# A change to a kernel

A Trainium2 kernel in Tile. Each change is traced through the code before it is run; then its result is given, and at the end why.

## The inputs

From the reference program:

~~~python
D_MODEL = 1024
BATCH = 1
SEQ = 512
DEPTH = 2
ATTN_HEADS = 16
ATTN_KV_HEADS = 4
ATTN_GROUP = ATTN_HEADS // ATTN_KV_HEADS
ATTN_HEAD_DIM = 64
ATTN_Q_DIM = ATTN_HEADS * ATTN_HEAD_DIM
ATTN_KV_DIM = ATTN_KV_HEADS * ATTN_HEAD_DIM
ATTN_IN_DIM = ATTN_Q_DIM + 2 * ATTN_KV_DIM
WINDOW = 128
ATTN_BLOCK = 128
ROPE_DIM = ATTN_HEAD_DIM // 4
ROPE_THETA = 500000.0
GDN_QK_HEADS = 8
GDN_V_HEADS = 16
GDN_HEAD_K = 128
GDN_HEAD_V = 128
GDN_CONV = 4
GDN_CHUNK = 64
GDN_KEY_DIM = GDN_QK_HEADS * GDN_HEAD_K
GDN_VAL_DIM = GDN_V_HEADS * GDN_HEAD_V
GDN_QKV_DIM = 2 * GDN_KEY_DIM + GDN_VAL_DIM
GDN_IN_DIM = GDN_QKV_DIM + GDN_VAL_DIM + 2 * GDN_V_HEADS
D_FF = 3 * D_MODEL
FFN_CONV = 3
N_ATTN_LAYERS = (DEPTH + 1) // 2
N_GDN_LAYERS = DEPTH // 2
EPS = 1e-6
kernel_name = "hybrid_swa_sink_gdn_convffn"
~~~

The reference program's inputs, by name, type and shape:

~~~text
x: float32 [1, 512, 1024]
positions: int32 [1, 512]
mixer_norm: float32 [2, 1024]
ffn_norm: float32 [2, 1024]
attn_w_in: float32 [1, 1024, 1536]
attn_q_gain: float32 [1, 64]
attn_k_gain: float32 [1, 64]
attn_sinks: float32 [1, 16]
attn_w_out: float32 [1, 1024, 1024]
gdn_w_in: float32 [1, 1024, 6176]
gdn_conv: float32 [1, 4, 4096]
gdn_a_log: float32 [1, 16]
gdn_dt_bias: float32 [1, 16]
gdn_norm: float32 [1, 128]
gdn_w_out: float32 [1, 2048, 1024]
ffn_w_up: float32 [2, 1024, 6144]
ffn_conv: float32 [2, 3, 3072]
ffn_conv_b: float32 [2, 3072]
ffn_w_down: float32 [2, 3072, 1024]
~~~

## The kernel

This version passes the check below. Parts that the changes do not touch are left out, as marked.

~~~python
import heapq
from contextlib import ExitStack
import numpy as np
import concourse.bass as bass
import concourse.tile as tile
from concourse import bacc, mybir
from concourse.bass_utils import run_bass_kernel_spmd
F32 = mybir.dt.float32
F32R = mybir.dt.float32r
I32 = mybir.dt.int32
AF = mybir.ActivationFunctionType
ALU = mybir.AluOpType
AX = mybir.AxisListType
P = 128
T = 512
NB = 4
D = 1024
KT = 8
EPS = 1e-6
def layout(x, positions, mixer_norm, ffn_norm, attn_w_in, attn_q_gain, attn_k_gain, attn_sinks,
           attn_w_out, gdn_w_in, gdn_conv, gdn_a_log, gdn_dt_bias, gdn_norm, gdn_w_out,
           ffn_w_up, ffn_conv, ffn_conv_b, ffn_w_down):
    c = np.ascontiguousarray
    a = {}
    a["xT"] = c(x[0].T.reshape(KT, P, T))
# ... lines 26 to 34 left out
    w = attn_w_in[0]
    w = np.concatenate([w[:, 1024:1280], w[:, :512], w[:, 1280:], w[:, 512:1024]], axis=1)
    a["win"] = c(w.reshape(2, 4, P, 6, 256).transpose(3, 0, 2, 1, 4)).reshape(6, 2, P, 1024)
    wo = attn_w_out[0].reshape(2, 2, 4, 64, D).transpose(0, 2, 1, 3, 4).reshape(KT, P, KT, P)
    a["wout"] = c(wo.reshape(2, 4, P, KT, P).transpose(0, 3, 2, 1, 4)).reshape(2, KT, P, 512)
    a["rows"] = c(np.concatenate([attn_q_gain[0], attn_k_gain[0], attn_sinks[0]]))
    a["pos"] = c(positions[0].reshape(NB, P).T)
    a["freq"] = (500000.0 ** (-np.arange(0, 16, 2, dtype=np.float64) / 16)).astype(np.float32)
    i, j = np.arange(P)[:, None], np.arange(2 * P)[None]
    a["band"] = np.where((i + P - j >= 0) & (i + P - j < P), 0.0, -1e30).astype(np.float32)
    a["cols"] = c(np.concatenate(cols, axis=1))
    w = gdn_w_in[0].reshape(KT, P, -1).transpose(1, 0, 2)
    a["gin"] = c(w[:, :, :6144].reshape(P, KT, 48, P).transpose(2, 0, 1, 3)).reshape(48, P, 1024)
    a["gba"] = c(w[:, :, 6144:]).reshape(P, KT * 32)
    a["gout"] = c(gdn_w_out[0].reshape(4, 4, P, 4, 2, P).transpose(0, 3, 2, 4, 1, 5)).reshape(4, 4, P, 1024)
    a["grow"] = c(np.concatenate([gdn_a_log[0], gdn_dt_bias[0]]))
    a["tri"] = c(np.triu(np.ones((P, P), np.float32)))
    a["low"] = np.where(np.arange(P)[None] < np.arange(P)[:, None], -1e30, 0.0).astype(np.float32)
    a["ident"] = np.eye(P, dtype=np.float32)
    r = np.arange(P)
    sel = [(r // 16 == n) for n in range(NB)] + [(r < 64) & (r % 16 == h) for h in range(16)]
    a["sel"] = c(np.stack(sel, axis=1).astype(np.float32))
    return a
C_MIX, C_FFN, C_FCONV, C_GCONV, C_GN, C_FB, C_END = 0, 16, 32, 176, 304, 305, 353
class Builder:
    def __init__(self, tc, ctx, ins, out):
        self.tc, self.nc, self.ins, self.out = tc, tc.nc, ins, out
        pool = lambda name, bufs, **kw: ctx.enter_context(tc.tile_pool(name=name, bufs=bufs, **kw))
        self.const = pool("const", 1)
        self.wp = pool("wp", 3)
        self.big = pool("big", 36)
        self.tmp = pool("tmp", 8)
        self.small = pool("small", 3)
        self.gx = pool("gx", 1)
        self.ps = pool("ps", 8, space=bass.MemoryType.PSUM)
        self.aux = tc.nc.sync
        self.queue, self.now, self.seq = [], 0, 0
        self.dram = pool("dram", 1, space=bass.MemoryType.DRAM)
        nc = self.nc
        self.cols = self.const.tile([P, C_END], F32, name="cols")
        self.ident = self.const.tile([P, P], F32, name="ident")
        self.ones = self.const.tile([P, 1], F32, name="ones")
        nc.vector.memset(self.ones, 1.0)
    def spawn(self, gen, delay=0):
        self.seq += 1
        heapq.heappush(self.queue, (self.now + delay, self.seq, gen))
    def pump(self, w=1):
        self.now += w
        while self.queue and self.queue[0][0] <= self.now:
            gen = heapq.heappop(self.queue)[2]
            try:
                self.spawn(gen, next(gen) or 1)
            except StopIteration:
                pass
    def until(self, done):
        while not done():
            assert self.queue
            self.pump()
    def drain(self):
        while self.queue:
            self.pump()
    def psum(self):
        return self.ps.tile([P, 512], F32, tag="ps", name="ps")
    def t2(self, dt=F32):
        return self.tmp.tile([P, T], dt, tag="t2", name="t2")
    def a2(self, dt=F32R):
        return self.big.tile([P, T], dt, tag="a2", name="a2")
    def col(self, i):
        return self.cols[:, i:i + 1]
    def weight(self, src, cols=1024, parts=1):
        nc = self.nc
        raw = self.wp.tile([P, 1024], F32, tag="raw", name="raw")
        hi = self.wp.tile([P, 1024], F32R, tag="whi", name="whi")
        lo = self.wp.tile([P, 1024], F32R, tag="wlo", name="wlo")
        w = cols // parts
        for i in range(parts):
            s = slice(i * w, (i + 1) * w)
            nc.sync.dma_start(raw[:, s], src[:, s])
            nc.scalar.copy(hi[:, s], raw[:, s])
            nc.vector.tensor_tensor(lo[:, s], raw[:, s], hi[:, s].bitcast(F32), op=ALU.subtract)
        return hi, lo
    def split(self, src, hi, lo):
        nc = self.nc
        nc.scalar.copy(hi, src)
        nc.vector.tensor_tensor(lo, src, hi.bitcast(F32), op=ALU.subtract)
    def mm3(self, ps, w, x, first, last):
        mm = self.nc.tensor.matmul
        mm(ps, w[0], x[0], start=first, stop=False)
        mm(ps, w[0], x[1], start=False, stop=False)
        mm(ps, w[1], x[0], start=False, stop=last)
    def dense(self, ps, hi, lo, x, n=KT, w=P, grain=2):
        for k in range(n):
            s = slice(k * w, (k + 1) * w)
            self.mm3(ps, (hi[:, s], lo[:, s]), x[k], k == 0, k == n - 1)
            if k % grain == grain - 1:
                self.pump(grain / 2)
    def rsqrt(self, y, x, n):
        nc = self.nc
        t = self.small.tile([P, 64], F32, tag="nt", name="nt")[:, :n]
        nc.vector.tensor_scalar(t.bitcast(I32), x.bitcast(I32), 1, None, op0=ALU.logical_shift_right)
        nc.vector.tensor_scalar(y.bitcast(I32), t.bitcast(I32), -1.0, float(0x5F3759DF), op0=ALU.mult, op1=ALU.add)
        nc.vector.tensor_scalar(x, x, -0.5, None, op0=ALU.mult)
        for _ in range(3):
            nc.vector.tensor_tensor(t, y, y, op=ALU.mult)
            nc.vector.tensor_tensor(t, t, x, op=ALU.mult)
            nc.vector.scalar_tensor_tensor(y, t, 1.5, y, op0=ALU.add, op1=ALU.mult)
    def norm_tile(self, h, m, gain):
        self.norm_square(h, m)
        self.norm_split(h, m, gain)
    def norm_square(self, h, m):
        nc = self.nc
        if m == 0:
            self.acc = self.t2()
            nc.scalar.activation(self.acc, h, AF.Square)
        else:
            sq = self.t2()
            nc.scalar.activation(sq, h, AF.Square)
            nc.vector.tensor_tensor(self.acc, self.acc, sq, op=ALU.add)
    def norm_split(self, h, m, gain):
        nc = self.nc
        if m == 0:
            self.u = []
        hi, lo = self.a2(), self.a2()
        g = self.col(gain + m)
        nc.scalar.activation(hi, h, AF.Copy, scale=g)
        nc.vector.scalar_tensor_tensor(lo, h, g, hi.bitcast(F32), op0=ALU.mult, op1=ALU.subtract)
        self.u.append((hi, lo))
    def norm_end(self, wait=2):
# ... lines 163 to 166 left out
        for t in range(NB):
            nc.tensor.matmul(ps[:, t:t + 1], acc[:, t * P:(t + 1) * P], self.ones, start=True, stop=True)
        v = self.small.tile([P, NB], F32, tag="rv", name="rv")
        nc.vector.tensor_scalar(v, ps[:, :NB], 1.0 / D, EPS, op0=ALU.mult, op1=ALU.add)
        r = self.small.tile([P, NB], F32, tag="rc", name="rc")
# ... lines 172 to 174 left out
        for t in range(NB):
            nc.tensor.matmul(pb[:, t * P:(t + 1) * P], r[:, t:t + 1].to_broadcast([P, P]), self.ident,
                             start=True, stop=True)
        bc = self.tmp.tile([P, T], F32, tag="rbc", name="rbc", bufs=1)
        nc.scalar.copy(bc, pb)
        self.rc, self.bc = r, bc
    def normalise(self, h, m, gain):
        nc = self.nc
        t = self.t2()
        nc.vector.tensor_tensor(t, h, self.bc, op=ALU.mult)
        hi, lo = self.a2(), self.a2()
        g = self.col(gain + m)
        nc.scalar.activation(hi, t, AF.Copy, scale=g)
        nc.vector.scalar_tensor_tensor(lo, t, g, hi.bitcast(F32), op0=ALU.mult, op1=ALU.subtract)
        self.u.append((hi, lo))
    def ffn(self, l, h, after):
        nc = self.nc
        u = self.u
        for third in range(3):
            act = []
            for j in range(third * 8, third * 8 + 8):
                gu = []
                for b in range(2):
                    hi, lo = self.weight(self.ins["up"][l, j, b])
                    ps = self.psum()
                    self.dense(ps, hi, lo, u)
# ... lines 201 to 204 left out
                nc.vector.tensor_tensor(g, gu[0], self.bc, op=ALU.mult)
                nc.scalar.activation(y, g, AF.Identity, bias=self.col(C_FB + l * 24 + j), scale=self.col(cw + 2))
                nc.vector.scalar_tensor_tensor(y[:, 1:], g[:, :T - 1], self.col(cw + 1), y[:, 1:], op0=ALU.mult, op1=ALU.add)
                nc.vector.scalar_tensor_tensor(y[:, 2:], g[:, :T - 2], self.col(cw), y[:, 2:], op0=ALU.mult, op1=ALU.add)
# ... lines 209 to 211 left out
                nc.vector.tensor_tensor(t, t, y, op=ALU.mult)
                hi, lo = self.a2(), self.a2()
                self.split(t, hi, lo)
                act.append((hi, lo))
# ... lines 216 to 222 left out
    def rope(self):
        nc = self.nc
        n = NB * 8
        V = nc.vector
        new = lambda: self.ax.tile([P, n], F32, tag="ra", name="ra", bufs=10)
        pos = self.ax.tile([P, NB], I32, name="pos", bufs=1)
        nc.sync.dma_start(pos, self.ins["pos"])
        fr = self.ax.tile([P, 8], F32, name="fr", bufs=1)
        nc.sync.dma_start(fr, self.ins["freq"].partition_broadcast(P))
        pf = self.ax.tile([P, NB], F32, name="pf", bufs=1)
# ... lines 233 to 240 left out
        c3 = float(np.float32(tp - c1 - c2))
        def nearest(x, scale):
            o = new()
            V.tensor_scalar(o, x, scale, magic, op0=ALU.mult, op1=ALU.add)
            V.tensor_scalar(o, o, -magic, None, op0=ALU.add)
            return o
        def wrap(r, k):
            for cc in (c1, c2, c3):
                V.scalar_tensor_tensor(r, k, -cc, r, op0=ALU.mult, op1=ALU.add)
# ... lines 250 to 264 left out
        A = nearest(ang, 1.0 / 4096)
        B = new()
# ... lines 267 to 273 left out
        V.tensor_tensor(B, B, r0, op=ALU.add)
        V.tensor_tensor(B, B, r1, op=ALU.add)
        wrap(B, nearest(B, 1.0 / tp))
        C = new()
# ... lines 278 to 280 left out
        self.cc = self.ax.tile([P, NB, 2, 8], F32, name="cc", bufs=1)
        self.sn = self.ax.tile([P, NB, 2, 8], F32, name="sn", bufs=1)
# ... lines 283 to 290 left out
    def attn_setup(self):
        nc = self.nc
        rows = self.ax.tile([P, 144], F32, name="rows", bufs=1)
        nc.sync.dma_start(rows, self.ins["rows"].partition_broadcast(P))
        self.rows = rows
        self.gcol = self.ax.tile([P, 2], F32, name="gcol", bufs=1)
# ... lines 297 to 301 left out
        self.band = self.ax.tile([P, 2 * P], F32, name="band", bufs=1)
        nc.sync.dma_start(self.band, self.ins["band"])
        self.rope()
    def qk_norm(self, pss, dst, gain):
        nc = self.nc
        V = nc.vector
        th = lambda t: t.rearrange("p (t h) -> p t h", h=4)
        ss = self.small.tile([P, 64], F32, tag="ss", name="ss")[:, :16]
        f = self.small.tile([P, 64], F32, tag="ss2", name="ss2")[:, :16]
        r2 = self.small.tile([P, NB], F32, tag="r2", name="r2")
        rt = self.rc.unsqueeze(2).broadcast_to([P, NB, 4])
        V.tensor_tensor(r2, self.rc, self.rc, op=ALU.mult)
# ... lines 314 to 322 left out
        V.tensor_tensor(th(ss), th(ss), r2.unsqueeze(2).broadcast_to([P, NB, 4]), op=ALU.mult)
        V.tensor_scalar(ss, ss, EPS, None, op0=ALU.add)
        self.rsqrt(f, ss, 16)
        V.tensor_tensor(th(f), th(f), rt, op=ALU.mult)
        g = self.rows[:, gain:gain + 16].unsqueeze(1).unsqueeze(1).broadcast_to([P, 2, 4, 16])
        for i in range(2):
# ... lines 329 to 335 left out
            tm = self.ax.tile([P, 2, 4, 16], F32, tag="rt", name="rt", bufs=2)
# ... lines 337 to 345 left out
    def attn(self, h, after):
# ... lines 347 to 350 left out
        self.ax = stack.enter_context(self.tc.tile_pool(name="ax", bufs=2))
        kT = [at.tile([P, T], F32, tag="a2", name="a2") for _ in range(4)]
        v = self.ax.tile([P, NB, 256], F32, tag="v", name="v", bufs=1)
        qT, ao, ready = {}, {}, set()
        def post(c, pss):
            while self.bc is None:
                yield 0.5
            if c == 3:
                for t in range(NB):
                    nc.scalar.activation(v[:, t], pss[t // 2][:, (t % 2) * 256:(t % 2) * 256 + 256], AF.Copy, scale=self.rc[:, t:t + 1])
                ready.add("v")
                return
            qn = self.ax.tile([P, 2, 8, 64], F32, tag="qn", name="qn", bufs=2)
            self.qk_norm(pss, qn, 64 if c == 0 else 0)
            qv = qn.rearrange("p i (t h) d -> p (i t) h d", h=4)
            if c == 0:
                kd = self.ax.tile([P, NB, 4, 2, 64], F32, tag="kd", name="kd", bufs=1)
                for i in range(2):
                    (nc.scalar.copy if i else nc.vector.tensor_copy)(kd[:, :, :, i], qv)
            yield 8 if c == 0 else 6
            dst = kT if c == 0 else [at.tile([P, T], F32, tag="a2", name="a2") for _ in range(2)]
            for i, x in enumerate(dst):
                pt = self.psum()
                for t in range(NB):
                    a = kd[:, t, i] if c == 0 else qv[:, t, 2 * i:2 * i + 2]
                    nc.tensor.transpose(pt[:, t * P:(t + 1) * P], a.rearrange("p h d -> p (h d)"), self.ident)
                nc.scalar.activation(x, pt, AF.Copy, scale=self.gcol[:, (c == 0):(c == 0) + 1])
                yield 1
            if c:
# ... lines 380 to 382 left out
        def lane(i):
            sc, pT = {}, {}
            for x in range(NB + 2):
                if x >= 2:
# ... lines 387 to 389 left out
                    if n == 0:
                        ao[i] = [(self.a2(), self.a2()) for _ in range(4)]
                    po = self.psum()
                    both = [pT.pop((n, j)) for j in range(2)]
                    for b in range(len(both[0])):
                        for j in range(2):
                            self.attn_values(n, 2 * i + j, both[j], v, po, b)
                    for g in range(4):
                        s = slice(n * P, (n + 1) * P)
# ... lines 399 to 414 left out
        def lanes():
            for i in range(2):
                yield from lane(i)
        for c in range(6):
            W = self.W0 if c == 0 else [self.weight(self.ins["win"][c, kp]) for kp in range(2)]
# ... lines 420 to 434 left out
        for i in range(2):
            self.until(lambda: ("o", i) in ready)
            for m in range(KT):
                hi, lo = self.weight(self.ins["wout"][i, m], 512)
                ps = self.psum()
                self.dense(ps, hi, lo, ao[i], 4, grain=1)
# ... lines 441 to 444 left out
    def attn_scores(self, n, kv, qT, kT):
        nc = self.nc
        W = P if n == 0 else 2 * P
        k0 = 0 if n == 0 else (n - 1) * P
        sc = self.ax.tile([P, 4, 2 * P], F32, tag="sc", name="sc", bufs=4)
        mx = self.small.tile([P, 4], F32, tag="mx", name="mx")
        nm = self.small.tile([P, 4], F32, tag="nm", name="nm")
        sm = self.small.tile([P, 4], F32, tag="sm", name="sm")
        es = self.small.tile([P, 4], F32, tag="es", name="es")
        sink = self.rows[:, 128 + kv * 4:128 + kv * 4 + 4]
        pss = [self.psum(), self.psum()]
        for g in range(4):
            r = slice((g % 2) * 64, (g % 2) * 64 + 64)
            nc.tensor.matmul(pss[g % 2][:, (g // 2) * W:(g // 2) * W + W], qT[g // 2][r, n * P:(n + 1) * P],
                             kT[r, k0:k0 + W], start=True, stop=True)
        for g in range(4):
            nc.vector.tensor_tensor_reduce(sc[:, g, :W], pss[g % 2][:, (g // 2) * W:(g // 2) * W + W],
                                           self.band[:, 2 * P - W:], 1.0, sink[:, g:g + 1], ALU.add, ALU.max, mx[:, g:g + 1])
        nc.vector.tensor_scalar(nm, mx, -1.0, None, op0=ALU.mult)
        nc.vector.tensor_tensor(es, sink, mx, op=ALU.subtract)
        nc.scalar.activation(es, es, AF.Exp)
        for g in range(4):
            nc.scalar.activation(sc[:, g, :W], sc[:, g, :W], AF.Exp, bias=nm[:, g:g + 1], accum_out=sm[:, g:g + 1])
        nc.vector.tensor_tensor(sm, sm, es, op=ALU.add)
        nc.vector.reciprocal(sm, sm)
        for g in range(4):
            (nc.gpsimd if g % 2 else nc.vector).tensor_scalar(sc[:, g, :W], sc[:, g, :W], sm[:, g:g + 1], None, op0=ALU.mult)
        return sc
    def attn_turn(self, n, sc):
        nc = self.nc
        out = []
        for b in range(1 if n == 0 else 2):
            pt = self.psum()
            for g in range(4):
                nc.tensor.transpose(pt[:, g * P:(g + 1) * P], sc[:, g, b * P:(b + 1) * P], self.ident)
            pT = self.ax.tile([P, T], F32, tag="pT", name="pT", bufs=6)
            nc.scalar.copy(pT, pt)
            out.append(pT)
        return out
    def attn_values(self, n, kv, pT, v, po, b):
        j, last = kv % 2, len(pT) - 1
        blk = n - last + b
        self.nc.tensor.matmul(po[j * 64:j * 64 + 64, :], v[:, blk, kv * 64:kv * 64 + 64], pT[b], start=b == 0, stop=b == last,
                              skip_group_check=True)
    def in_tile(self, j, u):
        hi, lo = self.weight(self.ins["gin"][j])
        ps = self.psum()
        self.dense(ps, hi, lo, u, grain=1)
        return ps
    def conv(self, j, ps, dst, raw=False):
        nc = self.nc
        g = ps
        if raw:
            g = self.t2()
            nc.vector.tensor_tensor(g, ps, self.bc, op=ALU.mult)
        cw = C_GCONV + j * 4
        nc.scalar.activation(dst, g, AF.Copy, scale=self.col(cw + 3))
        for i in range(1, 4):
            nc.vector.scalar_tensor_tensor(dst[:, i:], g[:, :T - i], self.col(cw + 3 - i), dst[:, i:], op0=ALU.mult, op1=ALU.add)
        nc.scalar.activation(dst, dst, AF.Silu)
    def turn(self, src):
        pt = self.psum()
        for n in range(NB):
            s = slice(n * P, (n + 1) * P)
            self.nc.tensor.transpose(pt[:, s], src[:, s], self.ident)
        return pt
    def hub(self, name, h=16):
        return self.gx.tile([P, NB, h], F32, name=name, bufs=1)
    def gates(self, u, ready):
        nc, gx = self.nc, self.gx
        V = nc.vector
        flat = lambda t: t.rearrange("p n h -> p (n h)")
        tri = gx.tile([P, P], F32, name="tri")
        low = gx.tile([P, P], F32, name="low")
        sel = gx.tile([P, 20], F32, name="sel")
        full = gx.tile([P, P], F32, name="full")
        grow = gx.tile([P, 32], F32, name="grow")
        self.aux.dma_start(tri, self.ins["tri"])
        self.aux.dma_start(low, self.ins["low"])
        self.aux.dma_start(sel, self.ins["sel"])
        self.aux.dma_start(grow, self.ins["grow"].partition_broadcast(P))
        V.memset(full, 1.0)
        self.lowr, self.identr = gx.tile([P, P], F32R, name="lowr"), gx.tile([P, P], F32R, name="identr")
        self.selr = gx.tile([P, 16], F32R, name="selr")
        nc.scalar.copy(self.lowr, low)
        nc.scalar.copy(self.identr, self.ident)
        nc.scalar.copy(self.selr, sel[:, 4:])
        hi, lo = self.weight(self.ins["gba"], 256)
        ps = self.psum()
        for k in range(KT):
            s = slice(k * 32, (k + 1) * 32)
            self.mm3(ps[:32], (hi[:, s], lo[:, s]), u[k], k == 0, k == KT - 1)
        ba = self.t2()
        V.tensor_tensor(ba[:32], ps[:32], self.bc[:32], op=ALU.mult)
        yield 2
        pt = self.psum()
        for t in range(NB):
            nc.tensor.transpose(pt[:, t * 32:(t + 1) * 32], ba[:32, t * P:(t + 1) * P], self.ident[:32, :32])
        pv = pt[:, :128].rearrange("p (n c) -> p n c", c=32)
        self.beta, x = self.hub("beta"), self.hub("gx")
        beta = self.beta
        V.tensor_scalar(beta, pv[:, :, 0:16], -1.0, 87.0, op0=ALU.mult, op1=ALU.min)
        V.tensor_tensor(x, pv[:, :, 16:32], grow[:, 16:32].unsqueeze(1).broadcast_to([P, NB, 16]), op=ALU.add)
        nc.scalar.activation(beta, beta, AF.Exp)
        V.tensor_scalar(beta, beta, 1.0, None, op0=ALU.add)
        V.reciprocal(beta, beta)
        ea = gx.tile([P, 16], F32, name="ea")
        nc.scalar.activation(ea, grow[:, 0:16], AF.Exp)
        e, q, s2 = self.hub("ge"), self.hub("gq"), self.hub("gs2")
        V.scalar_tensor_tensor(e, x, -1.0, x, op0=ALU.mult, op1=ALU.max)
        nc.scalar.activation(e, e, AF.Exp, scale=-1.0)
        V.tensor_scalar(q, e, 2.0, None, op0=ALU.add)
        V.reciprocal(q, q)
        V.tensor_tensor(e, e, q, op=ALU.mult)
        V.tensor_tensor(s2, e, e, op=ALU.mult)
        V.tensor_scalar(q, s2, 1.0 / 15, None, op0=ALU.mult)
        yield 2
        for d in (13, 11, 9, 7, 5, 3):
            V.scalar_tensor_tensor(q, q, 1.0 / d, s2, op0=ALU.add, op1=ALU.mult)
        V.scalar_tensor_tensor(q, q, 1.0, e, op0=ALU.add, op1=ALU.mult)
        V.tensor_scalar(x, x, 0.0, None, op0=ALU.max)
        V.scalar_tensor_tensor(x, q, 2.0, x, op0=ALU.mult, op1=ALU.add)
        V.scalar_tensor_tensor(x, x, -1.0, ea.unsqueeze(1).broadcast_to([P, NB, 16]), op0=ALU.mult, op1=ALU.mult)
        yield 2
        ps = self.psum()
        nc.tensor.matmul(ps[:, 0:64], tri, flat(x), start=True, stop=True)
        nc.tensor.matmul(ps[:, 64:128], full, flat(x), start=True, stop=True)
        both = gx.tile([P, 2, NB, 16], F32, name="both")
        self.gc, self.e1 = both[:, 0], both[:, 1]
        self.e2, self.egl = self.hub("e2"), self.hub("egl")
        pf = ps[:, :128].rearrange("p (i n h) -> p i n h", i=2, n=NB)
        V.tensor_copy(self.gc, pf[:, 0])
        V.tensor_tensor(self.e2, pf[:, 1], self.gc, op=ALU.subtract)
        nc.scalar.activation(self.e1, self.gc, AF.Exp)
        nc.scalar.activation(self.e2, self.e2, AF.Exp)
        nc.scalar.activation(self.egl, pf[:, 1], AF.Exp)
        yield 2
        pt = self.psum()
        nc.tensor.transpose(pt[:, 0:P], both.rearrange("p i n h -> p (i n h)"), self.ident)
        bt = gx.tile([P, P], F32, name="bt")
        V.tensor_copy(bt, pt[:, 0:P])
        self.rows2 = [self.a2().rearrange("p (n c) -> p n c", n=NB) for _ in range(2)]
        hi, lo = self.rows2
        for n in range(NB):
            nc.scalar.activation(hi[:, n], bt, AF.Copy, scale=sel[:, n:n + 1])
            V.scalar_tensor_tensor(lo[:, n], bt, sel[:, n:n + 1], hi[:, n].bitcast(F32), op0=ALU.mult, op1=ALU.subtract)
        self.ngc = self.hub("ngc")
        V.tensor_scalar(self.ngc, self.gc, -1.0, None, op0=ALU.mult)
        self.rowd = self.dram.tile([2, NB, 16, P], F32, name="rowd")
        self.aux.dma_start(self.rowd.rearrange("i n h c -> (i n h) c"), bt)
        ready.add("gates")
    def inv_norm(self, ss, name):
        r = self.hub(name, 8)
        self.nc.vector.tensor_scalar(ss, ss, EPS, None, op0=ALU.add)
        self.rsqrt(r.rearrange("p n h -> p (n h)"), ss.rearrange("p n h -> p (n h)"), 32)
        return r
    def gdn(self, h, hd, stack, after):
        nc, gx = self.nc, self.gx
        V = nc.vector
        dram = lambda nm, sh: self.dram.tile(sh, F32, name=nm)
        four = lambda t: t.rearrange("p (n c) -> p n c", n=NB)
        ready = set()
        u, self.u = self.u, []
        d = self.d = {nm: dram(nm + "d", [8, P, 2, NB, P]) for nm in ("v", "z", "D")}
        d["kt"] = dram("ktd", [8, P, T])
# ... lines 610 to 612 left out
        kT, qT = self.kT, self.qT = [], []
        ss = {"k": self.hub("ssk", 8), "q": self.hub("ssq", 8)}
        self.ssk, self.ssq = ss["k"], ss["q"]
        def post_qk(nm, j, ps):
            x = self.a2(F32)
            (kT if nm == "k" else qT).append(x)
            self.conv(j + (8 if nm == "k" else 0), ps, x, nm == "k")
            yield 7 if nm == "k" else 10
            pt = self.turn(x)
            if nm == "k":
                t = self.t2()
                nc.scalar.copy(t, pt)
                nc.scalar.dma_start(d["kt"][j], t)
            junk = self.t2()
# ... lines 627 to 630 left out
        def post_v(hh, ps):
            x = self.t2()
            self.conv(16 + hh, ps, x)
            yield 7
            pt = self.turn(x)
            vb = self.t2()
            for n in range(NB):
                s = slice(n * P, (n + 1) * P)
                nc.scalar.activation(vb[:, s], pt[:, s], AF.Copy, scale=self.beta[:, n, hh:hh + 1])
            nc.scalar.dma_start(d["v"][hh // 2, :, hh % 2], four(vb))
            ready.add(("v", hh))
# ... lines 642 to 649 left out
        st = ExitStack()
        sp = st.enter_context(self.tc.tile_pool(name="sp", bufs=1, reuse_waits="tile"))
        sy = ExitStack()
        xp = sy.enter_context(self.tc.tile_pool(name="xp", bufs=1, side="right", reuse_waits="tile"))
        X = xp.tile([P, 2, 32, 32], F32, name="X")
        self.spawn(self.decays(sp, X, ready))
        self.spawn(self.solve(xp, X, ready))
        outs = {}
        def enter():
            if "systems" in ready and "rx" not in ready:
                ready.add("rx")
                st.close()
                rx = st.enter_context(self.tc.tile_pool(name="rx", bufs=2, reuse_waits="tile"))
                self.spawn(self.recur(rx, ready, outs))
        count = {"z": 0, "q": 0, "v": 0}
        self.live, self.started = 26, 0
        def tile_in(nm):
            j = count[nm]
            count[nm] += 1
            if nm == "q":
                self.live += 1
                assert self.live <= 36
                self.spawn(post_qk("q", j, self.in_tile(j, un)))
            elif nm == "v":
                self.spawn(post_v(j, self.in_tile(16 + j, un)))
            else:
                ps = self.in_tile(32 + j, un)
                z = self.t2()
                nc.scalar.copy(z, ps)
                nc.scalar.dma_start(d["z"][j // 2, :, j % 2], four(z))
            enter()
# ... lines 681 to 685 left out
        def part(ps, m, W, q, ks):
            hi, lo = W
            for k in ks:
                s = slice((m % 2 * 4 + k) * P, (m % 2 * 4 + k + 1) * P)
                self.mm3(ps, (hi[:, s], lo[:, s]), outs[4 * q + k], k == 0, k == 3)
                self.pump(0.5)
        def end(ps, m, q):
            V.tensor_tensor(hp[m], hp[m], ps, op=ALU.add)
            if q == 3:
                after(m, hp[m])
        rest, r, g = "qvv" * 6, 0, 0
        while r < len(rest) or g < 12:
            q = g // 4
            if r < len(rest) and (r < 3 * self.started or not have(4 * q + 4)):
                tile_in(rest[r])
                r += 1
                if r == len(rest):
                    self.live -= 16
            elif have(4 * q + 4):
                if g == 0:
# ... lines 706 to 709 left out
                W = self.weight(self.ins["gout"][q, g % 4])
# ... lines 711 to 715 left out
                if g % 4 == 0:
                    self.live -= 8
            else:
                self.pump(0.5)
        self.until(lambda: have(14))
        begun = []
        for m in range(4):
            if m % 2 == 0:
                W = self.weight(self.ins["gout"][3, m // 2])
# ... lines 725 to 728 left out
        for m in range(KT):
# ... lines 730 to 732 left out
            else:
                if m % 2 == 0:
                    W = self.weight(self.ins["gout"][3, m // 2])
# ... lines 736 to 740 left out
    def decays(self, sp, X, ready):
        nc = self.nc
        V = nc.vector
        d, gc = self.d, None
        while "gates" not in ready or ("k", 7) not in ready:
            yield 1
        gc = self.gc
        self.rk = rk = self.inv_norm(self.ssk, "rk")
        pair = lambda t: t.unsqueeze(3).broadcast_to([P, NB, 8, 2])
        heads = lambda t: t.rearrange("p n (k j) -> p n k j", j=2)
        self.nbk, self.ca, self.ck = nbk, ca, ck = self.hub("nbk"), self.hub("ca"), self.hub("ck")
        V.tensor_tensor(heads(nbk), heads(self.beta), pair(rk), op=ALU.mult)
        V.tensor_scalar(nbk, nbk, -1.0, None, op0=ALU.mult)
        V.tensor_tensor(ca, nbk, self.e1, op=ALU.mult)
        V.tensor_tensor(heads(ck), heads(self.e2), pair(rk), op=ALU.mult)
        yield 3
        pt = self.psum()
        nc.tensor.transpose(pt[:64, 0:P], nbk.rearrange("p n h -> p (n h)"), self.ident)
        bt = self.gx.tile([64, P], F32, name="bt2")
        V.tensor_copy(bt, pt[:64, 0:P])
        for m in range(2):
            self.aux.dma_start(d["bk"][m].rearrange("h n c -> n h c"), bt[:, m * 64:m * 64 + 64])
        low4 = self.lowr.unsqueeze(1).broadcast_to([P, NB, P])
        for hk in range(8):
            kk = self.psum()
            for n in range(NB):
                s = slice(n * P, (n + 1) * P)
                nc.tensor.matmul(kk[:, s], self.kT[hk][:, s], self.kT[hk][:, s], start=True, stop=True)
            D = sp.tile([P, 2, NB, P], F32, tag="D", name="D", bufs=2)
            for j in range(2):
                h = 2 * hk + j
                pd = self.psum()
                one = self.selr[:, h:h + 1].to_broadcast([P, P])
                nc.tensor.matmul(pd, self.identr, low4, start=True, stop=False)
                nc.tensor.matmul(pd, one, self.rows2[0], start=False, stop=False)
                nc.tensor.matmul(pd, one, self.rows2[1], start=False, stop=True)
                for n in range(NB):
                    nc.scalar.activation(D[:, j, n], pd[:, n * P:(n + 1) * P], AF.Exp, bias=self.ngc[:, n, h:h + 1])
            nc.scalar.dma_start(d["D"][hk], D)
            yield 2
            kd = sp.tile([P, 2, NB, P], F32, tag="kd", name="kd", bufs=2)
            for n in range(NB):
                V.scalar_tensor_tensor(kd[:, :, n], kk[:, n * P:(n + 1) * P].unsqueeze(1).broadcast_to([P, 2, P]), rk[:, n, hk:hk + 1],
                                       D[:, :, n], op0=ALU.mult, op1=ALU.mult)
            for m in range(2):
                for i in range(2):
                    q = slice(m * 64 + i * 32, m * 64 + i * 32 + 32)
                    self.aux.dma_start(d["X"][m, 8 * hk:8 * hk + 8, i].rearrange("(j n) s c -> s j n c", j=2), kd[q, :, :, q])
            self.aux.dma_start(d["kk"][:, 2 * hk:2 * hk + 2], kd)
            yield 2
        self.live -= 2
        ready.add("systems")
    def solve(self, sp, X, ready):
        nc = self.nc
        V = nc.vector
        d = self.d
        while "systems" not in ready:
            yield 1
        bk = sp.tile([P, 2, 32], F32, name="bk")
        for m in range(2):
            ms = slice(m * 64, m * 64 + 64)
            self.aux.dma_start(bk[ms], d["bk"][m].rearrange("h n (i c) -> (h n) i c", i=2))
        self.aux.dma_start(X, d["X"].rearrange("m p i s c -> (m p) i s c"))
        for i in range(2):
            V.tensor_tensor(X[:, i], X[:, i], bk[:, i:i + 1].broadcast_to([P, 32, 32]), op=ALU.mult)
        yield 1
        for j in range(1, 31):
            w = 31 - j
            tm = sp.tile([P, 480], F32, name="tm")[:, :2 * j * w].rearrange("p (i s c) -> p i s c", i=2, c=w)
            V.tensor_tensor(tm, X[:, :, :j, j:j + 1].broadcast_to([P, 2, j, w]),
                            X[:, :, j:j + 1, j + 1:].broadcast_to([P, 2, j, w]), op=ALU.mult)
            V.tensor_tensor(X[:, :, :j, j + 1:], X[:, :, :j, j + 1:], tm, op=ALU.add)
            yield 1
        nc.gpsimd.memset(X.rearrange("p i s c -> p i (s c)")[:, :, ::33], 1.0)
        self.aux.dma_start(d["T"].rearrange("m p i s c -> (m p) i s c"), X)
        for i in range(2):
            for b in range(2):
                nat = sp.tile([P, 16, 32], F32, tag="nat", name="nat", bufs=3)
                cs = slice(b * 16, b * 16 + 16)
                nc.scalar.copy(nat, X[:, i, :, cs].rearrange("p s c -> p c s"))
                nc.scalar.dma_start(d["N"].rearrange("m p i c s -> (m p) i c s")[:, i, cs], nat)
        ready.add("solved")
    def recur(self, rx, ready, outs):
        sets = {0: (yield from self.prologue(rx, 0, ready))}
        def rest(pro, hk):
            sets[hk] = yield from pro
        for hk in range(8):
            while hk not in sets or (hk > 1 and ("o", 2 * hk - 4) not in ready):
                yield 0.5
            self.started = hk + 1
            chain = self.chain(rx, hk, sets[hk])
            pro = self.prologue(rx, hk + 1, ready) if hk < 7 else None
            o, step = None, 0
            while o is None:
                try:
                    w = next(chain)
                except StopIteration as e:
                    o, w = e.value, 0.5
                if pro is not None and (step == 0 or step > 2):
                    try:
                        next(pro)
                    except StopIteration as e:
                        sets[hk + 1], pro = e.value, None
                step += 1
                if o is None:
                    yield w
            if pro is not None:
                self.spawn(rest(pro, hk + 1))
            self.live -= 2
            self.spawn(self.epilogue(rx, hk, sets.pop(hk)[5], o, ready, outs))
    def prologue(self, rx, hk, ready):
        nc = self.nc
        V = nc.vector
        d = self.d
        hs = slice(2 * hk, 2 * hk + 2)
        big = lambda nm, bufs=2: rx.tile([P, 2, NB, P], F32, tag=nm, name=nm, bufs=bufs)
        TT, D, vb, kk = big("TT"), big("D"), big("vb"), big("kk", 1)
        NT = rx.tile([P, 2, NB, 64], F32, tag="NT", name="NT", bufs=1)
        kd = rx.tile([P, 2, NB - 1, P], F32, tag="kd", name="kd", bufs=2)
        qd = rx.tile([P, NB - 1, 2, P], F32, tag="qd", name="qd", bufs=2)
        mo = self.small.tile([P, 2, NB], F32, tag="mo", name="mo")
        have_v = lambda: ("v", 2 * hk) in ready and ("v", 2 * hk + 1) in ready
        early = have_v()
        nc.gpsimd.memset(TT, 0.0)
        nc.gpsimd.memset(NT[0:32, :, :, 32:64], 0.0)
        self.aux.dma_start(qd, self.rowd[1, 1:, hs].partition_broadcast(P))
        for j in range(2):
            self.aux.dma_start(kd[:, j], d["kt"][hk].rearrange("p (n c) -> p n c", n=NB)[:, :NB - 1])
        self.aux.dma_start(kk, d["kk"][:, hs])
        if "solved" not in ready:
            while "solved" not in ready:
                yield 1
            yield 4
        for a in range(3):
            q = slice(a * 32, a * 32 + 32)
            c = slice(32, 64) if a == 1 else slice(0, 32)
            nc.gpsimd.dma_start(NT[q, :, :, c].rearrange("p j n c -> p (j n) c"),
                               d["N"][a // 2, 8 * hk:8 * hk + 8, a % 2].rearrange("p c s -> c p s"))
        for a in range(4):
            q = slice(a * 32, a * 32 + 32)
            nc.gpsimd.dma_start(TT[q, :, :, q].rearrange("p j n c -> p (j n) c"),
                               d["T"][a // 2, 8 * hk:8 * hk + 8, a % 2].rearrange("p s c -> s p c"))
        self.aux.dma_start(D, d["D"][hk])
        if early:
            self.aux.dma_start(vb, d["v"][hk])
        yield 4 if hk else 16
        for j in range(2):
            ck = self.ck[:, :NB - 1, 2 * hk + j].unsqueeze(2).broadcast_to([P, NB - 1, P])
            nc.gpsimd.tensor_tensor(kd[:, j], kd[:, j], ck, op=ALU.mult)
        jn = [(j, n) for j in range(2) for n in range(NB)]
        px = self.psum()
        x1 = rx.tile([P, 2, NB, 32], F32, tag="x1", name="x1", bufs=1)
        for i, (j, n) in enumerate(jn):
            for m in range(2):
                a0, a1 = slice(m * 64, m * 64 + 32), slice(m * 64 + 32, m * 64 + 64)
                nc.tensor.matmul(px[a1, i * 32:i * 32 + 32], kk[a0, j, n, a1], NT[a0, j, n, 0:32], start=True, stop=True)
        nb = self.nbk[:, :, hs].rearrange("p n j -> p j n").unsqueeze(3)
        for m in range(2):
            a1 = slice(m * 64 + 32, m * 64 + 64)
            V.tensor_tensor(x1[a1], px[a1, :256].rearrange("p (j n c) -> p j n c", j=2, n=NB),
                            nb[a1].broadcast_to([32, 2, NB, 32]), op=ALU.mult)
        yield 1.5
        pt = self.psum()
        for i, (j, n) in enumerate(jn):
            for m in range(2):
                a0, a1 = slice(m * 64, m * 64 + 32), slice(m * 64 + 32, m * 64 + 64)
                nc.tensor.matmul(pt[a0, i * 32:i * 32 + 32], x1[a1, j, n], TT[a1, j, n, a1], start=True, stop=True)
            nc.tensor.matmul(pt[32:64, i * 32:i * 32 + 32], TT[32:64, j, n, 32:64], x1[32:64, j, n], start=True, stop=True)
        view = lambda p, w: p.rearrange("p (j n c) -> p j n c", j=2, n=NB)
        nc.scalar.copy(TT[0:32, :, :, 32:64], view(pt[0:32, :256], 32))
        nc.vector.tensor_copy(NT[32:64, :, :, 0:32], view(pt[32:64, :256], 32))
        nc.scalar.copy(TT[64:96, :, :, 96:128], view(pt[64:96, :256], 32))
        yield 1
        while ("q", hk) not in ready:
            yield 0.5
        for j in range(2):
            nc.gpsimd.tensor_tensor(qd[:, :, j], self.qT[hk][:, P:].rearrange("p (n c) -> p n c", c=P), qd[:, :, j], op=ALU.mult)
        qk = self.psum()
        for n in range(NB):
            s = slice(n * P, (n + 1) * P)
            nc.tensor.matmul(qk[:, s], self.kT[hk][:, s], self.qT[hk][:, s], start=True, stop=True)
        for n in range(NB):
            V.scalar_tensor_tensor(D[:, :, n], qk[:, n * P:(n + 1) * P].unsqueeze(1).broadcast_to([P, 2, P]), self.rk[:, n, hk:hk + 1],
                                   D[:, :, n], op0=ALU.mult, op1=ALU.mult)
        yield 1
        px = self.psum()
        for i, (j, n) in enumerate(jn):
            nc.tensor.matmul(px[64:128, i * 64:i * 64 + 64], kk[0:64, j, n, 64:128], NT[0:64, j, n], start=True, stop=True)
        x2 = rx.tile([P, 2, NB, 64], F32, tag="x2", name="x2", bufs=1)
        V.tensor_tensor(x2[64:128], view(px[64:128, :], 64), nb[64:128].broadcast_to([64, 2, NB, 64]), op=ALU.mult)
        yield 1.5
        pt = self.psum()
        for i, (j, n) in enumerate(jn):
            nc.tensor.matmul(pt[0:64, i * 64:i * 64 + 64], x2[64:128, j, n], TT[64:128, j, n, 64:128], start=True, stop=True)
        nc.scalar.copy(TT[0:64, :, :, 64:128], view(pt[0:64, :], 64))
        if not early:
            while not have_v():
                yield 0.5
            self.aux.dma_start(vb, d["v"][hk])
            yield 3
        else:
            yield 1
        return TT, D, vb, kd, qd, mo
    def chain(self, rx, hk, tiles):
        nc = self.nc
        V = nc.vector
        mm = nc.tensor.matmul
        TT, qk, vb, kd, qd, mo = tiles
        S = rx.tile([P, 2, P], F32, tag="S", name="S", bufs=2)
        o = [self.psum() for _ in range(2)]
        col = lambda j: slice(j * P, (j + 1) * P)
        both = lambda p: p[:, :2 * P].rearrange("p (j c) -> p j c", j=2)
        for n in range(NB):
# ... lines 954 to 964 left out
            vn = rx.tile([P, 2, P], F32, tag="vn", name="vn", bufs=2)
# ... lines 966 to 983 left out
    def epilogue(self, rx, hk, mo, o, ready, outs):
        nc = self.nc
        V = nc.vector
        four = lambda x: x.rearrange("p (n c) -> p n c", n=NB)
        z = rx.tile([P, 2, T], F32, tag="z", name="z", bufs=1)
# ... lines 989 to 994 left out
        rs = self.small.tile([P, 2, NB], F32, tag="rs", name="rs")
        ep = self.small.tile([P, NB], F32, tag="ep", name="ep")
# ... lines 997 to 1017 left out
    def load_h(self, stack):
        pool = stack.enter_context(self.tc.tile_pool(name="hp", bufs=1, side="right", reuse_waits="tile"))
        return [pool.tile([P, T], F32, name=f"h{m}") for m in range(KT)]
    def run(self, stages):
# ... lines 1022 to 1047 left out
        for i, s in enumerate(stages):
# ... lines 1049 to 1052 left out
            if s == "gdn":
                hd = self.dram.tile([KT, P, T], F32, name="hd")
# ... lines 1055 to 1063 left out
        stack.close()
def build(tc, ins, out, stages=("attn", "ffn0", "gdn", "ffn1")):
    with ExitStack() as ctx:
        Builder(tc, ctx, ins, out).run(stages)
def kernel(**inputs):
    arrays = layout(**{k: np.asarray(v) for k, v in inputs.items()})
    nc = bacc.Bacc("TRN2", target_bir_lowering=False, num_devices=1)
    ins = {k: nc.dram_tensor(f"in_{k}", v.shape, mybir.dt.from_np(v.dtype), kind="ExternalInput").ap()
           for k, v in arrays.items()}
    out = nc.dram_tensor("out_h", (KT, P, T), F32, kind="ExternalOutput").ap()
    with tile.TileContext(nc) as tc:
        build(tc, ins, out)
    r = run_bass_kernel_spmd(nc, [{f"in_{k}": v for k, v in arrays.items()}], core_ids=[0])
    return np.ascontiguousarray(r.results[0]["out_h"].reshape(D, T).T)[None]
~~~

## The check

Each version is built for the chip and then run in the instruction-level simulator with its race detector on. The run must end, and the outputs must be finite and agree with the reference within bounds. A version can fail by a data race, a semaphore race, a deadlock, NaN or inf, wrong values, a read of memory that it has not written, or a refusal by the build. The simulator fills memory that was never written with NaN and refuses most reads of bytes that still belong to an earlier tile. Tile gives a tile its slot at its first write; tiles of one tag take their slots in the order in which the code first writes them, while other ready work may be reordered; a deadlock over slots is found when the kernel is built. The race detector takes semaphore waits and drains, with what follows from them, as order. Queue order serves between TensorE's matmuls and transposes, except in the row-tile case below; on another engine it does not order a compute instruction's write after an earlier compute instruction's read, whatever the distance. It also counts as data races, when nothing orders them, two engines on one PSUM bank and 32-partition quadrant, reads included; two matmuls from different row tiles of one tiling mode into one bank and quadrant; and two Pool instructions in which different Q7 cores both read or both write the same 16 partitions, the cores being counted from each operand's start partition. A wait on an engine's compute instruction covers its earlier compute instructions. Most reads of SBUF or PSUM bytes last written under another tensor's name are refused, padding included.

## Change 1, to the kernel above

~~~diff
--- before.py
+++ after.py
@@ -49,10 +49,9 @@
     a["gout"] = c(gdn_w_out[0].reshape(4, 4, P, 4, 2, P).transpose(0, 3, 2, 4, 1, 5)).reshape(4, 4, P, 1024)
     a["grow"] = c(np.concatenate([gdn_a_log[0], gdn_dt_bias[0]]))
     a["tri"] = c(np.triu(np.ones((P, P), np.float32)))
-    a["low"] = np.where(np.arange(P)[None] < np.arange(P)[:, None], -1e30, 0.0).astype(np.float32)
     a["ident"] = np.eye(P, dtype=np.float32)
     r = np.arange(P)
-    sel = [(r // 16 == n) for n in range(NB)] + [(r < 64) & (r % 16 == h) for h in range(16)]
+    sel = [(r % 64 // 16 == n) for n in range(NB)] + [(r % 16 == h) for h in range(16)]
     a["sel"] = c(np.stack(sel, axis=1).astype(np.float32))
     return a
 C_MIX, C_FFN, C_FCONV, C_GCONV, C_GN, C_FB, C_END = 0, 16, 32, 176, 304, 305, 353
@@ -515,19 +514,14 @@
         V = nc.vector
         flat = lambda t: t.rearrange("p n h -> p (n h)")
         tri = gx.tile([P, P], F32, name="tri")
-        low = gx.tile([P, P], F32, name="low")
         sel = gx.tile([P, 20], F32, name="sel")
         full = gx.tile([P, P], F32, name="full")
         grow = gx.tile([P, 32], F32, name="grow")
         self.aux.dma_start(tri, self.ins["tri"])
-        self.aux.dma_start(low, self.ins["low"])
         self.aux.dma_start(sel, self.ins["sel"])
         self.aux.dma_start(grow, self.ins["grow"].partition_broadcast(P))
         V.memset(full, 1.0)
-        self.lowr, self.identr = gx.tile([P, P], F32R, name="lowr"), gx.tile([P, P], F32R, name="identr")
         self.selr = gx.tile([P, 16], F32R, name="selr")
-        nc.scalar.copy(self.lowr, low)
-        nc.scalar.copy(self.identr, self.ident)
         nc.scalar.copy(self.selr, sel[:, 4:])
         hi, lo = self.weight(self.ins["gba"], 256)
         ps = self.psum()
@@ -569,29 +563,30 @@
         ps = self.psum()
         nc.tensor.matmul(ps[:, 0:64], tri, flat(x), start=True, stop=True)
         nc.tensor.matmul(ps[:, 64:128], full, flat(x), start=True, stop=True)
-        both = gx.tile([P, 2, NB, 16], F32, name="both")
-        self.gc, self.e1 = both[:, 0], both[:, 1]
+        both = gx.tile([P, 3, NB, 16], F32, name="both")
+        self.gc, self.e1 = both[:, 1], both[:, 2]
         self.e2, self.egl = self.hub("e2"), self.hub("egl")
         pf = ps[:, :128].rearrange("p (i n h) -> p i n h", i=2, n=NB)
-        V.tensor_copy(self.gc, pf[:, 0])
+        V.tensor_copy(both[:, 0:2], pf[:, 0:1].broadcast_to([P, 2, NB, 16]))
         V.tensor_tensor(self.e2, pf[:, 1], self.gc, op=ALU.subtract)
         nc.scalar.activation(self.e1, self.gc, AF.Exp)
         nc.scalar.activation(self.e2, self.e2, AF.Exp)
         nc.scalar.activation(self.egl, pf[:, 1], AF.Exp)
         yield 2
         pt = self.psum()
-        nc.tensor.transpose(pt[:, 0:P], both.rearrange("p i n h -> p (i n h)"), self.ident)
-        bt = gx.tile([P, P], F32, name="bt")
-        V.tensor_copy(bt, pt[:, 0:P])
-        self.rows2 = [self.a2().rearrange("p (n c) -> p n c", n=NB) for _ in range(2)]
-        hi, lo = self.rows2
+        nc.tensor.transpose(pt[:, 0:P], both[:, 0:2].rearrange("p i n h -> p (i n h)"), self.ident)
+        nc.tensor.transpose(pt[:, P:2 * P], both[:, 1:3].rearrange("p i n h -> p (i n h)"), self.ident)
+        bt = gx.tile([P, 2, P], F32, name="bt")
+        V.tensor_copy(bt, pt[:, 0:2 * P].rearrange("p (i c) -> p i c", i=2))
+        self.rows2 = rows = self.a2().rearrange("p (n c) -> p n c", n=NB)
         for n in range(NB):
-            nc.scalar.activation(hi[:, n], bt, AF.Copy, scale=sel[:, n:n + 1])
-            V.scalar_tensor_tensor(lo[:, n], bt, sel[:, n:n + 1], hi[:, n].bitcast(F32), op0=ALU.mult, op1=ALU.subtract)
+            nc.scalar.activation(rows[:, n], bt[:, 0], AF.Copy, scale=sel[:, n:n + 1])
+        for n in range(NB):
+            V.scalar_tensor_tensor(rows[64:, n], bt[64:, 0], sel[64:, n:n + 1], rows[64:, n].bitcast(F32), op0=ALU.mult, op1=ALU.subtract)
         self.ngc = self.hub("ngc")
         V.tensor_scalar(self.ngc, self.gc, -1.0, None, op0=ALU.mult)
         self.rowd = self.dram.tile([2, NB, 16, P], F32, name="rowd")
-        self.aux.dma_start(self.rowd.rearrange("i n h c -> (i n h) c"), bt)
+        self.aux.dma_start(self.rowd.rearrange("i n h c -> (i n h) c"), bt[:, 1])
         ready.add("gates")
     def inv_norm(self, ss, name):
         r = self.hub(name, 8)
@@ -662,7 +657,7 @@
                 rx = st.enter_context(self.tc.tile_pool(name="rx", bufs=2, reuse_waits="tile"))
                 self.spawn(self.recur(rx, ready, outs))
         count = {"z": 0, "q": 0, "v": 0}
-        self.live, self.started = 26, 0
+        self.live, self.started = 25, 0
         def tile_in(nm):
             j = count[nm]
             count[nm] += 1
@@ -760,7 +755,6 @@
         V.tensor_copy(bt, pt[:64, 0:P])
         for m in range(2):
             self.aux.dma_start(d["bk"][m].rearrange("h n c -> n h c"), bt[:, m * 64:m * 64 + 64])
-        low4 = self.lowr.unsqueeze(1).broadcast_to([P, NB, P])
         for hk in range(8):
             kk = self.psum()
             for n in range(NB):
@@ -771,13 +765,12 @@
                 h = 2 * hk + j
                 pd = self.psum()
                 one = self.selr[:, h:h + 1].to_broadcast([P, P])
-                nc.tensor.matmul(pd, self.identr, low4, start=True, stop=False)
-                nc.tensor.matmul(pd, one, self.rows2[0], start=False, stop=False)
-                nc.tensor.matmul(pd, one, self.rows2[1], start=False, stop=True)
+                nc.tensor.matmul(pd, one, self.rows2, start=True, stop=True)
                 for n in range(NB):
                     nc.scalar.activation(D[:, j, n], pd[:, n * P:(n + 1) * P], AF.Exp, bias=self.ngc[:, n, h:h + 1])
+                nc.gpsimd.affine_select(D[:, j], D[:, j], [[0, NB], [1, P]], ALU.is_ge, 0.0, base=0, channel_multiplier=-1)
+            yield 3
             nc.scalar.dma_start(d["D"][hk], D)
-            yield 2
             kd = sp.tile([P, 2, NB, P], F32, tag="kd", name="kd", bufs=2)
             for n in range(NB):
                 V.scalar_tensor_tensor(kd[:, :, n], kk[:, n * P:(n + 1) * P].unsqueeze(1).broadcast_to([P, 2, P]), rk[:, n, hk:hk + 1],
@@ -787,8 +780,8 @@
                     q = slice(m * 64 + i * 32, m * 64 + i * 32 + 32)
                     self.aux.dma_start(d["X"][m, 8 * hk:8 * hk + 8, i].rearrange("(j n) s c -> s j n c", j=2), kd[q, :, :, q])
             self.aux.dma_start(d["kk"][:, 2 * hk:2 * hk + 2], kd)
-            yield 2
-        self.live -= 2
+            yield 1
+        self.live -= 1
         ready.add("systems")
     def solve(self, sp, X, ready):
         nc = self.nc
~~~

### Trace

1. Hunks in order.
- `layout`: the `low` input goes. `sel` columns 0..3 become `r % 64 // 16 == n`, and columns 4..19 become `r % 16 == h` for all 128 rows.
- `gates` head: the tiles `low`, `lowr` and `identr`, one DMA and two ACT copies go.
- `gates` tail: `both` grows to [P,3,4,16]; there are two transposes into one PSUM tile; `bt` becomes [P,2,P]; `rows2` becomes one `a2` tile; the `rowd` DMA source is `bt[:, 1]`.
- `gdn`: `self.live` starts at 25.
- `decays`: `low4` goes; one matmul replaces three; an `affine_select` on Pool is added; the yields become 3 and 1; `live -= 1`.

2. The `both` layout. `V.tensor_copy(both[:, 0:2], pf[:, 0:1].broadcast_to([P, 2, NB, 16]))` reads one PSUM input with a zero step and writes 128 fp32 columns of SBUF. Slots 0 and 1 hold the cumulative gate. `self.gc` is slot 1, written by this copy, and `self.e1` is slot 2, written by `activation(self.e1, self.gc, AF.Exp)`. Every byte has a writer before the transposes.

3. The transposes. `both[:, 0:2]` flattens to 128 contiguous columns from 0, and `both[:, 1:3]` to 128 from column 64. The first result has rows 0..63 = gc(n,h) and rows 64..127 = the same gc. The second has gc in rows 0..63 and e1 in rows 64..127. Could the second transpose in the bank disturb the first? By the Trainium skill's PSUM page, a first-flag write clears written-bits and not data, and nothing accumulates afterwards. The fp32 columns 0..127 and 128..255 are disjoint, and the bank's 2 KiB holds both. `V.tensor_copy(bt, pt[:, 0:2 * P]...)` covers exactly what was written.

4. `rowd`. Its rows are (i n h): i=0 is gc and i=1 is e1, 128 rows in all. `bt[:, 1]` has that order. `prologue` reads `self.rowd[1, 1:, hs]`, which is e1, as before.

5. `rows2`. For n=0, `sel` is one in rows 0..15 and 64..79. ACT writes `rows[:, 0]` = rounded gc there and zero elsewhere. VectorE then overwrites rows 64..127 with `bt*sel - rows`, the residual, in place at unit step. All operands start at partition 64 and span 64 partitions, the scalar `sel[64:, n:n+1]` included, so the two SBUF tensor inputs share a quadrant. There is one data writer per element after ACT, and Tile tracks that dependency. For n=3 the rows are 48..63 and 112..127; the pattern is the same. The unselected rows give 0 - 0.

6. The matmul `nc.tensor.matmul(pd, one, self.rows2, start=True, stop=True)`. `one` has ones at rows h, 16+h, ..., 112+h. For column block n only rows 16n+h and 64+16n+h are nonzero there, so `pd` = hi + lo = gc[c,h] in every output row. The old selector was limited to `r < 64`; now rows 64 and up of `rows2` hold the residual, so extending it is needed and is done. The accuracy is that of the old two-matmul sum. N is 512, one bank.

7. The mask. The old term was -1e30 where column < row, before Exp. The new line is `affine_select(D[:, j], D[:, j], [[0, NB], [1, P]], ALU.is_ge, 0.0, base=0, channel_multiplier=-1)`. The index value is c - p. At p=0 all columns are kept; at p=64 columns 64..127 are kept; at p=127 only column 127 is kept. That is the complement of `c < p`, so the polarity and the diagonal match. The pattern counts 4 x 128 match `D[:, j]`. The operands are in SBUF, so Pool's ban on PSUM is not touched.

8. Can Exp overflow first? For c < p the argument is gc[c] - gc[p], which is non-negative because x is minus a softplus times exp(a_log). Over up to 127 steps it passes 88 when the mean decay is above about 0.7. The inputs' values are not printed, so this stays possible. A resulting inf lies only in places with c < p, or near them never: for c >= p the argument is at most about zero. The select replaces these with the fill 0.0 rather than multiplying by zero, so no NaN arises if it is a true select. `kd`, the DMA to `d["D"]` and the later `prologue` product all come after the select. Whether an inf in a tile in passing is counted is not settled by the code; `beta` clamps its exponent at 87, which shows that overflow was a concern elsewhere. This remains the one open risk.

9. Order around the select. ACT writes four blocks of `D[:, j]`, Pool reads and writes them, ACT's queue issues the DMA, and VectorE reads D. They all touch one tile, so Tile emits the waits. The two Pool instructions, j=0 and j=1, use disjoint columns, and both operands start at partition 0, so core k serves the same 16 partitions on both sides. The j=1 select does not read the j=0 output. Neighbouring Pool work starting at other partitions, such as `NT[0:32...]`, touches other tiles. With D at bufs=2, the third trip's ACT write waits for the DMA and for the `kd` products of trip one, through tile release.

10. Slots. `kk` is now held over `yield 3` instead of 2. `in_tile` with grain=1 pumps 0.5 per k, 4 per tile, so about one more PSUM tile is taken meanwhile, against eight slots. The reader of `kk` needs D, `rk` and a `kd` slot, not a PSUM slot taken during the yield. Nothing closes into a cycle.

11. `live`. The old 26 = 16 for the pairs of u, 8 for kT and 2 for `rows2`; the new is 25 with one `rows2` tile. The end of `decays` gives back 1. The assertion `self.live <= 36` is looser by one at its worst before that point and equal after it. The tag's allocation count drops by the same one.

12. Removed names. `lowr`, `identr`, `low4` and `ins["low"]` have no remaining printed use. Parts of `gdn` and `chain` are left out and are not guessed at. In `gx`, `low`, `lowr` and `identr` free 1536 bytes per partition against 256 more for `both` and 512 more for `bt`, so the space shrinks.

13. Weighing. The layout, selector, residual and live count all close. The riskiest new access is the Pool select over D after an unmasked Exp; its index c - p and fill 0.0 remove every possible overflow before any consumer. An inf in passing is possible and depends on inputs that are not printed. The forecast is a pass, with E as the main alternative.

Verdict before the run: it passes the check (chance of passing: 68 in 100).

### Result

The version produced NaN or inf.

~~~text
NonfiniteError: dt.float32@ps_5902_set+128:[[512, 128], [1, 128]]_acted has 282 nonfinite elements, 1.72119140625%
~~~

## Trying a fix

Step 8 found this fault. The `_acted` result is the unmasked Exp of `decays`: offset 128 is block n=1 of `pd`, and 282 of 128 x 128 elements, 1.7212 per cent, overflowed. The later select comes too late, so the exponent must be capped before Exp.

~~~diff
--- before.py
+++ after.py
@@ -768,5 +768,6 @@
                 nc.tensor.matmul(pd, one, self.rows2, start=True, stop=True)
                 for n in range(NB):
-                    nc.scalar.activation(D[:, j, n], pd[:, n * P:(n + 1) * P], AF.Exp, bias=self.ngc[:, n, h:h + 1])
+                    V.tensor_scalar(D[:, j, n], pd[:, n * P:(n + 1) * P], self.ngc[:, n, h:h + 1], 0.0, op0=ALU.add, op1=ALU.min)
+                nc.scalar.activation(D[:, j], D[:, j], AF.Exp)
                 nc.gpsimd.affine_select(D[:, j], D[:, j], [[0, NB], [1, P]], ALU.is_ge, 0.0, base=0, channel_multiplier=-1)
             yield 3
~~~

Every exponent is now at most 0, so Exp stays within 1. For c >= p the true exponent is already non-positive, and the cap removes only rounding; elsewhere the select writes 0.0. No tile or slot is added, and `pd` is released by VectorE instead of ScalarE, with Tile's waits in between. The remaining risks are the select's polarity, which the failed run may not have reached, and the accuracy of the merged residual rows. Chance of passing: 86 in 100.

The patched version passed the check.

The pass confirms that bounding the exponent before Exp removes the overflow, with polarity and accuracy good enough here; it was not run on a chip. The patch cures the fault and keeps the single matmul and the select. It gives up ScalarE's direct read of `pd`: VectorE makes four added passes, and one Exp waits for all four blocks. "must be capped" is too strong: a mask before Exp would also serve. No other printed place needs mending.

## Why change 1 failed

The deciding rule is the check's: a version fails by NaN or inf, and the message shows that this covers a value on the way and not only the outputs.

Before the change, `nc.tensor.matmul(pd, self.identr, low4, start=True, stop=False)` put -1e30 at c < p ahead of Exp.

On a chip the select overwrites those places before any consumer; if it is a true select, nothing is harmed. No chip run was made, so harm is unclear.

The trace in hindsight. Step 8 reached the mechanism but turned away: "Whether an inf in a tile in passing is counted is not settled by the code". The check's list fails a version by NaN or inf without limiting that to the outputs, and the message settles it. The clamp `87.0` in `beta` shows that exponents were being kept in range.

Step 8's own estimate, a mean decay of about 0.7 over 127 steps, is sound; the input values are not printed, so overflow was a strong risk rather than a certainty. Its phrase "or near them never" says nothing.

Step 13 then let the select "remove every possible overflow before any consumer", though the check looks at Exp's result itself.

Step 10 is loose: one more yield unit is two k steps, a quarter of an `in_tile`, and the two yields still sum to 4. Step 9 is wrong that `NT[0:32...]` starts at another partition: it starts at 0, as the selects do, so the same cores serve the same partitions and nothing follows from the slip; being in another tile would not have excused a different start. The patched version passed with the select and the merged rows kept, so no second fault showed.

To carry over. When a mask moves from before an Exp to after it, bound the argument at the masked places: the discarded values are still computed, and a check that counts inf on the way rejects them even if a select overwrites them.
